# A change to a kernel

A Trainium2 kernel in raw Bass. Each change is traced through the code before it is run; then its result is given, and at the end why.

## The inputs

From the reference program:

~~~python
D_MODEL = 1024
BATCH = 1
SEQ = 256
DEPTH = 2
GRID_W = 64
CTX_LEN = 256
HEAD_DIM = 64
A_HEADS = (D_MODEL // HEAD_DIM) // 2
A_KV_HEADS = 2
A_WIDTH = A_HEADS * HEAD_DIM
B_HEADS = (D_MODEL // HEAD_DIM) // 2
B_WIDTH = B_HEADS * HEAD_DIM
DECAY_LORA = 64
ICLR_LORA = 64
GATE_LORA = 128
C_HEADS = D_MODEL // HEAD_DIM
C_KV_HEADS = 4
C_WIDTH = C_HEADS * HEAD_DIM
WINDOW = 128
Q_BLOCK = 128
D_FF = 2816
N_MOD = 9
ROPE_THETA = 10000.0
EPS = 1e-6
GN_EPS = 64e-5
NEG_BIG = -1e30
A_COLS = A_WIDTH + 2 * A_KV_HEADS * HEAD_DIM
A_SPLITS = (A_WIDTH, A_WIDTH + A_KV_HEADS * HEAD_DIM)
RWKV_COLS = 3 * B_WIDTH + 2 * DECAY_LORA + 2 * ICLR_LORA + GATE_LORA
RWKV_SPLITS = (B_WIDTH, 2 * B_WIDTH, 3 * B_WIDTH, 3 * B_WIDTH + 2 * DECAY_LORA,
               3 * B_WIDTH + 2 * DECAY_LORA + 2 * ICLR_LORA)
EVEN_COLS = A_COLS + RWKV_COLS
ODD_COLS = C_WIDTH + 2 * C_KV_HEADS * HEAD_DIM
ODD_SPLITS = (C_WIDTH, C_WIDTH + C_KV_HEADS * HEAD_DIM)
ATTN_QBLOCK = 128
def setup_inputs(seed=0):
    out = dict(first_inputs(seed))
    for name, value in second_inputs(seed + 1).items():
        if name != "x":
            out[name + "_2"] = value
    return out
def setup_inputs(seed=0):
    import zlib
    import numpy as np
    out = dict(_drawn_inputs(seed))
    spreads = {}
    factors = {'q_gain': 8.0,
     'k_gain': 8.0,
     'rwkv_w2': 4.206,
     'rwkv_k_k': 6.811,
     'rwkv_k_a': 4.948,
     'rwkv_gn_w': 8.0,
     'rwkv_gn_b': 8.0,
     'sink': 8.0,
     'l0_norm_2': 5.519,
     'l0_b_mod_2': 3.897,
     'l0_mla_q_norm_2': 8.0,
     'l0_mla_w_uq_2': 4.408,
     'l0_mla_kv_norm_2': 8.0,
     'l0_mlstm_conv_b_2': 64.0,
     'l0_mlstm_b_i_2': 63.922,
     'l0_mlstm_norm_2': 6.803,
     'l1_norm_2': 3.949,
     'l1_b_mod_2': 4.035,
     'l1_gla_norm_2': 8.0,
     'l1_na_rpb_2': 8.0}
    for name, (base, spread) in spreads.items():
        noise = np.random.default_rng([zlib.crc32(name.encode()), seed]).standard_normal(out[name].shape)
        drawn = base * np.exp(spread * noise) if base else spread * noise
        out[name] = __import__('jax').numpy.asarray(drawn.astype(out[name].dtype))
    for name, factor in factors.items():
        out[name] = (out[name] * factor).astype(out[name].dtype)
    return out
~~~

## The kernel

This version passes the check below. Parts that the changes do not touch are left out, as marked.

~~~python
from contextlib import ExitStack
import numpy as np
import concourse.bass as bass
from concourse import mybir
F32 = mybir.dt.float32
F32R = mybir.dt.float32r
I32 = mybir.dt.int32
ALU = mybir.AluOpType
ACT = mybir.ActivationFunctionType
AX = mybir.AxisListType
P = 128
D = 1024
KT = D // P
TC = 256
T = 2 * TC
TT = T // P
DFF = 2816
FT = DFF // P
GRID_W = 64
HD = 64
EPS, GN_EPS = 1e-6, 64e-5
NEG = -1e30
DECAY_C = float(np.exp(-0.5))
RING = 4
OUT_PARTS = (8, 7, 7)
# ... lines 26 to 29 left out
CTX, LAT, ALL = (0, TC), (TC, T), (0, T)
# ... lines 31 to 38 left out
TABLES = [("reset", T), ("ident64", HD), ("wmask", 2 * P), ("cosme", TC), ("sinme", TC), ("cosmo", TC), ("sinmo", TC), ("cosmk", TC),
          ("sinmk", TC)]
SMALL = [("w2", 512), ("a2", 512), ("g2", 512), ("wg", 256)]
def offsets(table):
    at, out = 0, {}
    for name, n in table:
        out[name] = (at, n)
        at += n
    return out, at
MOD_BATCHES = [(0, 16), (16, 60), (60, 80), (80, 124), (124, 144), (144, 188), (188, 192)]
LN_EXP = "natural_log_exp_and_others"
# ... lines 50 to 61 left out
SLABS = [("mods", MOD_BATCHES[0][1]), ffn_stage(0), ("even_in", 21), ("even_out", KT), ffn_stage(1), ffn_stage(2),
         ("odd_in", 12), ("odd_out", KT), ffn_stage(3), ("l0_in", 30), ("mla_up", 6), ("l0_out", KT), ("l1_in", 29),
         ("l1_out", KT)]
SLAB_AT, N_SLABS = offsets(SLABS)
MULTIPLIED = []
for stage, n in SLABS:
    MULTIPLIED += [(f"ffn_in{stage[-1]}", IN_SLABS), (f"ffn_out{stage[-1]}", OUT_SLABS)] if stage.startswith("ffn") else [(stage, n)]
DONE_AT, _ = offsets(MULTIPLIED)
# ... lines 70 to 78 stand in the diff
FFNS = [(ALL, 2 * KT), (ALL, 8 * KT), (ALL, 72 + 2 * KT), (LAT, 72 + 8 * KT)]
LINEARS = [("even_in", 21, 1), ("odd_in", 12, 4), ("l0_in", 30, 6), ("l1_in", 29, 7)]
LINEAR_RUNS = [[(13, ALL), (3, ALL), (3, ALL), (2, ALL)], [(8, LAT), (4, ALL)], [(30, ALL)], [(1, ALL), (4, ALL), (4, ALL), (4, LAT), (8, ALL), (8, LAT)]]
# ... lines 82 to 92 left out
def linear_copies_before(p, who):
    return 2 + sum((n + 1 - who) // 2 for _, n, _ in LINEARS[:p])
# ... lines 95 to 103 left out
    return sum(len(attention_pairs(which)) for which in ATTENTIONS[:a])
def build(nc, xin, ctx2, condrows, stream_k, stream_f, vecs, consts, tables, small, nabias, out):
    VO, NV = offsets(VECS)
    CO, NCST = offsets(CONSTS)
    TO, _ = offsets(TABLES)
    SO, NS = offsets(SMALL)
    with ExitStack() as ctx:
        def sb(name, shape):
            return ctx.enter_context(nc.sbuf_tensor(name, shape, F32))
        def sem(name):
            return ctx.enter_context(nc.semaphore(name))
        X = sb("residual_stream", [P, KT, T])
        with ExitStack() as shared:
            H_HI = shared.enter_context(nc.sbuf_tensor("input_hi", [P, KT, T], F32R))
            HID = shared.enter_context(nc.sbuf_tensor("hidden_hi_lo", [P, 44, T], F32R))
            shared.enter_context(nc.sbuf_tensor("hidden_work", [P, 6, T], F32))
            H_LO = shared.enter_context(nc.sbuf_tensor("input_lo", [P, KT, T], F32R))
            SPLIT = shared.enter_context(nc.sbuf_tensor("weights_hi_lo", [P, 2, 2, D], F32R))
# ... lines 122 to 125 left out
        ring = sb("weight_ring", [P, RING, D])
# ... lines 127 to 129 left out
        MODS = sb("modulation", [P, 192, 2])
# ... lines 131 to 136 left out
        banks = ctx.enter_context(nc.psum_tensor("bank", [P, 8, 512], F32))
        pb = [banks[:, i, :] for i in range(8)]
# ... lines 139 to 148 left out
        def TAB(name, i=0, n=None):
            first = {"cosme": "cosme", "sinme": "cosme", "cosmo": "cosme", "sinmo": "cosme", "cosmk": "cosme",
# ... lines 151 to 164 left out
        def segments(cols):
            return [(s, a, b) for s, (a, b) in enumerate((CTX, LAT)) if a >= cols[0] and b <= cols[1]]
# ... lines 167 to 173 left out
        slot_full = [sem(f"slot_full{i}") for i in range(RING)]
        slab_done = sem("slab_multiplied")
# ... lines 176 to 180 left out
        hi_ready = sem("weights_hi_ready")
        split_ready = sem("weights_lo_ready")
        first_ready = sem("first_weights_lo_ready")
        tables_loaded = sem("tables_loaded")
        squared = sem("tile_squared")
        squares_added = sem("squares_of_tiles_added")
        summed = sem("squares_summed")
# ... lines 188 to 194 stand in the diff
        hidden_hi = sem("hidden_tile_hi_ready")
        hidden_split = sem("hidden_tile_lo_ready")
        ffn_added = sem("ffn_tile_added")
        mixer_added = sem("mixer_tile_added")
# ... lines 199 to 209 left out
        mixer_ready = sem("mixer_output_ready")
        def take(pe, n, i=None, per=0):
# ... lines 212 to 241 stand in the diff
            act.wait_ge(vectors_loaded, 16)
            act.wait_ge(prepared, 1)
# ... lines 244 to 247 left out
            act.activation(EXTRA[:, :, :], EXTRA[:, :, :], ACT.Silu).then_inc(cond_ready, 1)
        def inputs_scalar(act):
# ... lines 250 to 256 stand in the diff
            dve.memset(epsb[:, 0:1], EPS)
            dve.memset(epsb[:, 1:2], HD * EPS)
# ... lines 259 to 267 left out
        def counted(i, c, step):
            return c if i is None else i * step + c
# ... lines 270 to 274 left out
        def mod_place(dve, lo, i=None):
            o = VO["bmod0"][0] + lo
            at = slice(lo, lo + 4) if i is None else bass.ds(i * 4 + lo, 4)
            bias = vec[:, o:o + 4] if i is None else vec[:, bass.ds(i * 4 + o, 4)]
# ... lines 279 to 282 left out
        def first_mods_tensor(pe):
            pe.wait_ge(columns_ready, 1)
            for n in range(FIRST_MODS):
# ... lines 286 to 295 left out
                mm.then_inc(slab_done, 1)
# ... lines 297 to 303 left out
        def first_mods_scalar(act):
            for u in range(FIRST_MODS // UNIT):
                act.wait_ge(slab_done, UNIT * (u + 1))
                if u:
                    act.wait_ge(mod_turned, u)
                act.activation(MOD_ROWS, pb[MOD_BANK][:, 0:TC], ACT.Copy).then_inc(mod_copied, 1)
# ... lines 310 to 314 left out
        def mods_vector(dve, b):
            lo, hi = MOD_BATCHES[b]
            dve.drain()
            for q in range(lo // KT, hi // KT):
                group = MODS[:, q * KT:(q + 1) * KT, :]
                if q in MOD_SCALES:
                    dve.tensor_scalar(group, group, 1.0, None, ALU.add)
                    if MOD_SCALES[q] is not None:
                        dve.drain()
                        dve.tensor_tensor(group, group, along(V(MOD_SCALES[q], 0, KT), 2), ALU.mult)
                if q in MOD_HALF_GATES:
# ... lines 326 to 337 stand in the diff
            act.activation(WORK[:, 0, a:b], pb[bank][:, a:b], ACT.Ln, bias=epsb[:, 0:1], scale=1.0 / D)
            act.drain()
            act.activation(pb[bank + 1][:, a:b], WORK[:, 0, a:b], ACT.Exp, scale=-0.5).then_inc(rooted, 1)
        NORMED = WORK[:, 12:20, :]
# ... lines 342 to 360 stand in the diff
            for kt in range(1, KT - 1):
                pool.wait_ge(squared, place * KT + kt + 1)
                pool.tensor_tensor(SQ[:, 0, a:b], SQ[:, 0, a:b], SQ[:, kt, a:b], ALU.add)
                pool.drain()
            pool.drain().then_inc(squares_added, 1)
        def sum_squares(pe, cols, bank, place):
            a, b = cols
            added = place in ADDED_PLACES
            if added:
                pe.wait_ge(squares_added, ADDED_PLACES.index(place) + 1)
                pe.matmul(pb[bank][:, a:b], V("ones", 0, P), SQ[:, 0, a:b], start=True, stop=False)
            for kt in range(KT - 1 if added else 0, KT):
                pe.wait_ge(squared, place * KT + kt + 1)
                mm = pe.matmul(pb[bank][:, a:b], V("ones", 0, P), SQ[:, kt, a:b], start=kt == 0, stop=kt == KT - 1)
# ... lines 375 to 411 stand in the diff
                                         in1=pb[bank + 1][:, a:b], op0=ALU.mult, op1=ALU.mult).then_inc(scaled, 1)
        def linear_tensor(pe, p, between=None):
# ... lines 414 to 450 stand in the diff
                run += steps
            if beside is not None:
                for _ in beside:
                    pass
        def linear_out(at, i, a, b):
            return BIG[:, at, a:b] if i is None else BIG[:, bass.ds(i * 4 + at, 1), a:b].rearrange("p o t -> p (o t)")
        def linear_scalar(act, p, beside=None):
            stage, n, _ = LINEARS[p]
            n0, p0 = SLAB_AT[stage][0], DONE_AT[stage][0]
# ... lines 460 to 466 stand in the diff
                                   scale=linear_scale(p, m)).then_inc(copied[0], 1)
            linear_steps(act, p, step, beside)
        def linear_vector(dve, p, beside=None):
            stage, n, _ = LINEARS[p]
# ... lines 471 to 477 stand in the diff
                    out = linear_out(linear_place(p, m), i, a, b)
                    if linear_scale(p, m) == 1.0:
                        dve.tensor_copy(out, pb[m % 4][:, a:b]).then_inc(copied[1], 1)
                    else:
                        dve.tensor_scalar(out, pb[m % 4][:, a:b], linear_scale(p, m), None, ALU.mult).then_inc(copied[1], 1)
            linear_steps(dve, p, step, beside)
        def all_copied(eng, p, who):
            eng.wait_ge(copied[who], linear_copies_before(p + 1, who))
        def add_tile(dve, cols, x, gate, bank, added):
            for s, p, q in segments(cols):
# ... lines 488 to 490 left out
        OUT_HI, OUT_LO = HID[:, 0:KT, :], HID[:, KT:2 * KT, :]
# ... lines 492 to 501 stand in the diff
                            pe.wait_ge(mixer_split, r * KT + n + 1)
                        mm = split_product(pe, pb[k][:, a:b], k, kt, OUT_HI[:, kt, a:b], OUT_LO[:, kt, a:b], n == 0,
                                           n == KT - 1)
                    mm.then_inc(slab_done, 1)
# ... lines 506 to 518 stand in the diff
            n0, p0, s0 = SLAB_AT[stage][0], DONE_AT[stage][0], SPLIT_AT[stage][0]
            for n, kt in enumerate(MIXER_ORDER[r]):
                dve.wait_ge(mixer_hi, r * KT + n + 1)
                dve.tensor_tensor(OUT_LO[:, kt, a:b], H[:, kt, a:b], OUT_HI[:, kt, a:b].bitcast(F32), ALU.subtract)\
                   .then_inc(mixer_split, 1)
            for m in range(KT):
                if m + 2 < KT:
                    split_lo(dve, m, n0 + m + 2, s0 + m + 3)
                dve.wait_ge(slab_done, p0 + m + 1)
                add_tile(dve, cols, X[:, m, :], MODS[:, gate + m, :], pb[m % 4], mixer_added)
        HIDDEN, GATE = WORK[:, 17:19, :], WORK[:, 19, :]
# ... lines 530 to 553 stand in the diff
                    pe.wait_ge(ffn_added, i * 4 + (f * KT + k + 1))
# ... lines 555 to 561 stand in the diff
                            mm = split_product(pe, pb[4 + k][:, a:b], s, q, HID[:, t, a:b], HID[:, FT + t, a:b], t == 0,
                                               t == FT - 1)
                            t += 1
                        mm.then_inc(slab_done, 1)
        def out_slabs(f):
            n0 = SLAB_AT[f"ffn{f}"][0]
            return [(n0 + ffn_slab(f, IN_SLABS + s), OUT_PARTS[s % len(OUT_PARTS)] * P) for s in range(OUT_SLABS)]
        def hidden_tile(t, i, a, b):
            return HID[:, t, a:b] if i is None else HID[:, bass.ds(i * 2 + t, 1), a:b].rearrange("p o t -> p (o t)")
        def ffn_scalar(act, f):
# ... lines 572 to 584 stand in the diff
                        act.activation(hidden_tile(t + j, i, a, b), HIDDEN[:, j, a:b], ACT.Copy).then_inc(hidden_hi, 1)
                    else:
                        act.wait_ge(hidden, counted(i, 1 + f * FT + t + j + 1, 2))
                        act.activation(GATE[:, a:b], pb[2 * j][:, a:b], ACT.Silu).then_inc(gated, 1)
# ... lines 589 to 604 stand in the diff
                        dve.drain()
# ... lines 606 to 614 stand in the diff
                        dve.tensor_tensor(hidden_tile(FT + t + j, i, a, b), HIDDEN[:, j, a:b],
                                          hidden_tile(t + j, i, a, b).bitcast(F32), ALU.subtract).then_inc(hidden_split, 1)
                    if mods_beside(f):
                        mod_product(dve, n + 2 * k + 3, k, i, 8)
                if mods_beside(f):
                    mod_place(dve, MOD_BATCHES[FFN_BATCHES[f]][0] + 2 * t, i)
# ... lines 621 to 623 left out
            lo, hi = MOD_BATCHES[FFN_BATCHES[f] + 1] if mods_beside(f) else (0, 0)
            if mods_beside(f):
                mods_vector(dve, FFN_BATCHES[f])
            for s in range(2, len(slabs) + 2):
# ... lines 628 to 636 left out
                if (s - 1) % len(OUT_PARTS) == 0:
                    kt = (s - 1) // len(OUT_PARTS) - 1
                    dve.wait_ge(slab_done, p1 + s - 1)
# ... lines 640 to 643 left out
                    ins.then_inc(ffn_added, 1)
# ... lines 645 to 665 left out
        def attend_tensor(pe, a):
# ... lines 667 to 673 left out
            for it in range(n + 3):
                if it < n:
# ... lines 676 to 679 left out
                    for b in range(2):
                        q, k, _ = attention_operands(which, t, b, qt)
# ... lines 682 to 705 left out
        def attend_vector(dve, a):
# ... lines 707 to 713 left out
            for it in range(n + 4):
                if it < n:
# ... lines 716 to 723 left out
                    if which == "na":
                        bias = WORK[:, 0:8, :].rearrange("p a (b k) -> p (a b) k", k=TC)[:, 2 * it:2 * it + 2, :]
# ... lines 726 to 764 left out
        def attend_scalar(act, a):
# ... lines 766 to 768 left out
            for it in range(n + 2):
                if it < n:
# ... lines 771 to 776 left out
                    if which == "odd":
                        first = 0 if qt == 3 else 1
                        act.activation(st[:, 2 + first:4, :], st[:, first:2, :], ACT.Exp)
                    for b in range(2):
                        ins = act.activation(PROBS[it % 2][:, b, 0:nk], pb[2 * (it % 2) + b][:, 0:nk], ACT.Exp,
                                             bias=st[:, 0, b:b + 1], accum_out=st[:, 4, b:b + 1])
# ... lines 783 to 881 left out
        def mla_heads_scalar(act):
# ... lines 883 to 885 left out
            for i in range(5):
                act.activation(WORK[:, i, :], BIG[:, i, :], ACT.Square).then_inc(qk_squared, 1)
# ... lines 888 to 895 left out
            for h in range(8):
                act.wait_ge(slab_done, UPD + h // 2 + 1)
                act.activation(WORK[:, h, :], pb[h][:, :], ACT.Copy, scale=96 ** -0.5).then_inc(q_copied, 1)
            act.wait_ge(slab_done, UPD + 5)
            for t in range(4):
                act.activation(WORK[0:HD, 8 + t, :], pb[t][0:HD, :], ACT.Copy)
                act.activation(EXTRA[HD:P, t, :], pb[t][HD:P, :], ACT.Copy).then_inc(k_copied, 1)
# ... lines 903 to 907 left out
            for t in range(4):
                act.activation(WORK[HD:P, 8 + t, :], BIG[HD:P, 29, :], ACT.Copy).then_inc(rope_spread, 1)
        def mla_heads_tensor(pe):
# ... lines 911 to 914 left out
            for i in range(5):
                bank, first, last = (0, 0, 2) if i < 3 else (1, 3, 4)
# ... lines 917 to 922 left out
            for n in range(4):
# ... lines 924 to 933 left out
                mm.then_inc(slab_done, 1)
            for n in range(2):
# ... lines 936 to 941 left out
                mm.then_inc(slab_done, 1)
# ... lines 943 to 948 left out
        def mla_heads_vector(dve):
# ... lines 950 to 954 left out
            dve.wait_ge(slab_done, UPD + 6)
# ... lines 956 to 962 left out
            dve.drain().then_inc(mq_rotated, 1)
# ... lines 964 to 970 stand in the diff
            all_copied(pe, 3, 1)
# ... lines 972 to 1004 left out
        FACTORS = [[WORK[:, 12 + i, :] for i in range(3)], [SPARE[:, i, :] for i in range(3)]]
# ... lines 1006 to 1015 left out
        kk_squared, kk_summed, kk_rooted, kk_ready = (sem(f"removal_key_{x}") for x in ("squared", "summed", "rms", "ready"))
# ... lines 1017 to 1023 left out
        x_ready, x_copied = sem("off_block_product_ready"), sem("off_block_product_copied")
# ... lines 1025 to 1033 left out
        def wkv_ahead_vector(dve):
            for i in range(15):
                dve.drain()
                if i % 2 == 0:
                    dve.wait_ge(copied[0], linear_copies_before(0, 0) + i // 2 + 1)
# ... lines 1039 to 1166 left out
            def turn(n, i, bank):
                for tt in range(TT):
                    mm = pe.transpose(pb[bank][:, tok(tt)], FACTORS[n % 2][i][:, tok(tt)], C("ident"))
                mm.then_inc(factors_turned, 1)
# ... lines 1171 to 1528 left out
        ACOL, EMCOL = (WORK[:, 10, i * TT * ROWS:(i + 1) * TT * ROWS].rearrange("p (t r) -> p t r", r=ROWS) for i in range(2))
# ... lines 1530 to 1762 left out
        out_squared, out_summed, out_rooted = (sem(f"readout_{x}") for x in ("squared", "summed", "rms_ready"))
# ... lines 1764 to 1909 left out
        def gla_tensor(pe):
# ... lines 1911 to 1941 left out
            def mix(g):
                early, late = (2, 3) if g < 2 else (3, 2)
# ... lines 1944 to 2021 left out
        def _(pe):
# ... lines 2023 to 2060 left out
            gain_norm_tensor(pe, 1)
        @block.vector
# ... lines 2063 to 2098 stand in the diff
            gla_vector(dve)
            readout_vector(dve, 1)
# ... lines 2101 to 2103 left out
        def _(act):
# ... lines 2105 to 2143 left out
        def load_table(pool, first, last, stage):
            a, b = TO[first][0], sum(TO[last])
            pool.wait_ge(slab_done, sum(DONE_AT[stage]))
            pool.dma_start(SPARE[:, :, :].rearrange("p a t -> p (a t)")[:, 3 * T:3 * T + b - a], tables[:, a:b])\
                .then_inc(tables_loaded, 16)
        @block.gpsimd
        def _(pool):
# ... lines 2151 to 2161 stand in the diff
            wkv_gpsimd(pool)
            first_splits_gpsimd(pool, "even_out")
            pool.wait_ge(mixer_ready, KT)
# ... lines 2165 to 2190 stand in the diff
        @block.sync
        def _(sp):
            sp.dma_start(vec[:, :], vecs).then_inc(vectors_loaded, 16)
            sp.dma_start(X[:, :, :], xin).then_inc(x_loaded, 16)
            def last_read(n):
                stage = [name for name, (at, _) in SLAB_AT.items() if at <= n][-1]
                q = n - SLAB_AT[stage][0]
                if stage.startswith("ffn"):
                    f = int(stage[-1])
                    slabs = [ffn_slab(f, s) for s in range(IN_SLABS + OUT_SLABS)]
                    each = 2 if mods_beside(f) else 1
# ... lines 2202 to 2215 stand in the diff
                    left, count, step = last_read(n - RING)
                    sp.wait_ge(left, count if i is None else i * step + count)
                sp.dma_start(ring[:, n % RING, 0:src.shape[-1]], src).then_inc(slot_full[n % RING], 16)
            row = 0
            for stage, count in SLABS:
                n = SLAB_AT[stage][0]
                first, looped = min(count, RING if n == 0 else 2 * RING), count
# ... lines 2223 to 2227 left out
                turns = (looped - first) // RING
# ... lines 2229 to 2246 left out
            sp.dma_start(out, X[:, :, TC:T]).then_inc(stored, 16)
# ... lines 2248 to 2292 left out
def lay_out(a):
# ... lines 2294 to 2305 left out
    def ffn(f, w_in, w_out):
        w_in = tiled(w_in.reshape(D, 2, FT, P).transpose(0, 2, 1, 3).reshape(D, 2 * DFF))
        slabs = [w_in[:2]]
        if mods_beside(f):
            lo, hi = MOD_BATCHES[2 * f + 1][0], MOD_BATCHES[2 * f + 2][1]
# ... lines 2311 to 2340 left out
        cols = np.concatenate([q, none(32)] if h % 2 == 0 else [q[64:], none(32), q[:64]])
# ... lines 2342 to 2376 left out
    bias = a["l1_na_rpb_2"][:, k // GRID_W - q // GRID_W + 7, np.clip(k % GRID_W - q % GRID_W + 15, 0, 30)]
    start = np.clip(q % GRID_W - 8, 0, GRID_W - 16)
    inside = (k % GRID_W >= start) & (k % GRID_W < start + 16)
    bias = np.where(inside, bias, np.float32(NEG))
    bias = np.stack([bias[2 * t + b, (qt - 2) * P:(qt - 1) * P] for t, qt in attention_pairs("na") for b in range(2)], 1)
# ... lines 2382 to 2401 left out
~~~

## The check

Each version is built for the chip and then run in the instruction-level simulator with its race detector on. The run must end, and the outputs must be finite and agree with the reference within bounds. A version can fail by a data race, a semaphore race, a deadlock, NaN or inf, wrong values, a read of memory that it has not written, or a refusal by the build. The simulator fills memory that was never written with NaN and refuses most reads of bytes that still belong to an earlier tile. The race detector takes semaphore waits and drains, with what follows from them, as order. Queue order serves between TensorE's matmuls and transposes, except in the row-tile case below; on another engine it does not order a compute instruction's write after an earlier compute instruction's read, whatever the distance. It also counts as data races, when nothing orders them, two engines on one PSUM bank and 32-partition quadrant, reads included; two matmuls from different row tiles of one tiling mode into one bank and quadrant; and two Pool instructions in which different Q7 cores both read or both write the same 16 partitions, the cores being counted from each operand's start partition. A wait on an engine's compute instruction covers its earlier compute instructions. Most reads of SBUF or PSUM bytes last written under another tensor's name are refused, padding included.

## Change 1, to the kernel above

~~~diff
--- before.py
+++ after.py
@@ -70,9 +70,13 @@
 SPLIT_AT, _ = offsets([(stage, n) for stage, (_, n) in DONE_AT.items()
                        if not stage.startswith(("mods", "mla_up"))])
 FIRST_SPLITS = [stage for stage in SPLIT_AT if not stage.startswith("ffn_out")]
-VECTOR_SPLIT_AT, _ = offsets([(stage, n - 2 if stage in FIRST_SPLITS else n) for stage, (_, n) in SPLIT_AT.items()])
-NORMS = [(ALL, 0, KT, 0, 0), (ALL, 3 * KT, 4 * KT, 0, 1), (ALL, 6 * KT, 7 * KT, 4, 2),
-         (ALL, 72, 72 + KT, 0, 3), (ALL, 72 + 3 * KT, 72 + 4 * KT, 0, 4), (LAT, 72 + 6 * KT, 72 + 7 * KT, 4, 5),
+def gpsimd_splits(stage):
+    return 0 if stage.startswith("ffn_out") else 2 if stage.endswith("_out") else 1
+FIRST_AT, _ = offsets([(stage, gpsimd_splits(stage)) for stage in FIRST_SPLITS])
+VECTOR_SPLIT_AT, _ = offsets([(stage, n - gpsimd_splits(stage)) for stage, (_, n) in SPLIT_AT.items()])
+EARLY = -1
+NORMS = [(ALL, 0, KT, 2, 0), (ALL, 3 * KT, 4 * KT, 2, 1), (ALL, 6 * KT, 7 * KT, 4, 2),
+         (ALL, 72, 72 + KT, 2, 3), (ALL, 72 + 3 * KT, 72 + 4 * KT, 2, 4), (LAT, 72 + 6 * KT, 72 + 7 * KT, 4, 5),
          (ALL, 144, 144 + KT, 2, 7), (ALL, 168, 168 + KT, 4, 8)]
 GAIN_NORMS = [("fgain", 0, 6), ("fn", 4, 9)]
 FFN_BATCHES = (1, 3, 5)
@@ -188,7 +192,7 @@
         rooted = sem("rms_ready")
         scaled = sem("tile_scaled")
         modulated = sem("tile_modulated")
-        input_split = sem("tile_split")
+        input_split = [sem("tile_split_by_vector"), sem("tile_split_by_gpsimd")]
         copied = [sem("tile_copied_by_scalar"), sem("tile_copied_by_vector")]
         gated = sem("gate_tile_silu")
         hidden = sem("hidden_tile_ready")
@@ -212,30 +216,47 @@
             full = 16 * (n // RING + 1)
             pe.wait_ge(slot_full[n % RING], full if i is None else i * (16 * per // RING) + full)
             return ring[:, n % RING, :]
+        EARLY_SPLIT = HID[:, 36:40, :].rearrange("p (h a) t -> p h (a t)", h=2)
+        def split_place(place):
+            return EARLY_SPLIT if place == EARLY else SPLIT[:, place % 2, :, :]
         def split_hi(act, place, n, words=D, i=None, per=0):
             w = take(act, n, i, per)
-            act.activation(SPLIT[:, place % 2, 0, 0:words], w[:, 0:words], ACT.Copy).then_inc(hi_ready, 1)
+            act.activation(split_place(place)[:, 0, 0:words], w[:, 0:words], ACT.Copy).then_inc(hi_ready, 1)
         def split_lo(eng, place, n, count, words=D, ready=split_ready):
             eng.wait_ge(hi_ready, count)
-            eng.tensor_tensor(SPLIT[:, place % 2, 1, 0:words], ring[:, n % RING, 0:words],
-                              SPLIT[:, place % 2, 0, 0:words].bitcast(F32), ALU.subtract).then_inc(ready, 1)
+            eng.tensor_tensor(split_place(place)[:, 1, 0:words], ring[:, n % RING, 0:words],
+                              split_place(place)[:, 0, 0:words].bitcast(F32), ALU.subtract).then_inc(ready, 1)
         def first_slab(stage, k):
             return SLAB_AT["ffn" + stage[-1] if stage.startswith("ffn") else stage][0] + k
-        def first_splits_scalar(act, stage):
+        def first_split_scalar(act, stage, k):
             names = list(SPLIT_AT)
             if stage != names[0]:
-                last = names[names.index(stage) - 1]
-                act.wait_ge(slab_done, sum(DONE_AT[last]))
-            for k in range(2):
-                split_hi(act, k, first_slab(stage, k))
+                at, n = DONE_AT[names[names.index(stage) - 1]]
+                act.wait_ge(slab_done, at + n - 1 if k == 0 and n % 2 == 0 else at + n)
+            split_hi(act, EARLY if k == 2 else k, first_slab(stage, k))
         def first_splits_gpsimd(pool, stage):
-            for k in range(2):
+            for k in range(gpsimd_splits(stage)):
                 split_lo(pool, k, first_slab(stage, k), SPLIT_AT[stage][0] + k + 1, D, first_ready)
+        def first_splits_vector(dve, stage):
+            for k in (1, 2):
+                split_lo(dve, EARLY if k == 2 else k, first_slab(stage, k), SPLIT_AT[stage][0] + k + 1)
+        def wait_input(pe, norm, kt):
+            pe.wait_ge(input_split[kt % 2], norm * KT // 2 + kt // 2 + 1)
+        def first_products(pe, stage, norm, cols):
+            a, b = cols
+            pe.wait_ge(first_ready, FIRST_AT[stage][0] + 1)
+            pe.wait_ge(split_ready, VECTOR_SPLIT_AT[stage][0] + 1)
+            for kt in range(KT):
+                wait_input(pe, norm, kt)
+                for m in range(2):
+                    mm = split_product(pe, pb[m][:, a:b], m, kt, H_HI[:, kt, a:b], H_LO[:, kt, a:b], kt == 0, kt == KT - 1)
+                    if kt == KT - 1:
+                        mm.then_inc(slab_done, 1)
         def split_product(pe, out, place, q, x_hi, x_lo, first, last):
-            w = slice(q * P, (q + 1) * P)
-            pe.matmul(out, SPLIT[:, place % 2, 0, w], x_hi, start=first, stop=False)
-            pe.matmul(out, SPLIT[:, place % 2, 0, w], x_lo, start=False, stop=False)
-            return pe.matmul(out, SPLIT[:, place % 2, 1, w], x_hi, start=False, stop=last)
+            w, weights = slice(q * P, (q + 1) * P), split_place(place)
+            pe.matmul(out, weights[:, 0, w], x_hi, start=first, stop=False)
+            pe.matmul(out, weights[:, 0, w], x_lo, start=False, stop=False)
+            return pe.matmul(out, weights[:, 1, w], x_hi, start=False, stop=last)
         def setup_scalar(act):
             act.sem_inc(copied[0], 2)
             act.sem_inc(gated, 2)
@@ -250,7 +271,6 @@
             act.wait_ge(x_loaded, 16)
         def setup_vector(dve):
             dve.sem_inc(copied[1], 2)
-            dve.sem_inc(split_ready, 2)
             dve.sem_inc(hidden, 2)
             dve.sem_inc(ffn_added, 4)
             dve.sem_inc(mixer_added, 4)
@@ -326,12 +346,25 @@
                     dve.tensor_scalar(group, group, 0.5, None, ALU.mult)
             dve.drain().then_inc(mods_ready, 1)
         SQ = WORK[:, 20:28, :]
-        def square_tiles(act, cols, x_ready, x0):
+        def square_tile(act, cols, kt, x_ready, x0):
             a, b = cols
-            for kt in range(KT):
-                if x_ready is not None:
-                    act.wait_ge(x_ready, x0 + kt)
-                act.activation(SQ[:, kt, a:b], X[:, kt, a:b], ACT.Square).then_inc(squared, 1)
+            if x_ready is not None:
+                act.wait_ge(x_ready, x0 + kt)
+            act.activation(SQ[:, kt, a:b], X[:, kt, a:b], ACT.Square).then_inc(squared, 1)
+        def last_squares(act, cols, x_ready, x0, stage):
+            early = KT - 1 if x_ready is ffn_added else 5
+            for kt in range(early, KT - 2):
+                square_tile(act, cols, kt, x_ready, x0)
+            if stage is not None:
+                first_split_scalar(act, stage, 0)
+            if early < KT - 1:
+                square_tile(act, cols, KT - 2, x_ready, x0)
+            act.preload_act_table_set(LN_EXP)
+            if stage is not None:
+                first_split_scalar(act, stage, 1)
+            square_tile(act, cols, KT - 1, x_ready, x0)
+            if stage is not None:
+                first_split_scalar(act, stage, 2)
         def root(act, cols, bank, place):
             a, b = cols
             act.wait_ge(summed, place + 1)
@@ -342,19 +375,31 @@
         def norm_scalar(act, n, stage, x_ready=None, x0=0):
             cols, shift, scale, bank, place = NORMS[n]
             a, b = cols
-            act.preload_act_table_set(LN_EXP)
-            square_tiles(act, cols, x_ready, x0)
+            if n in (0, 6):
+                act.preload_act_table_set(LN_EXP)
+                for kt in range(KT):
+                    square_tile(act, cols, kt, x_ready, x0)
+            else:
+                last_squares(act, cols, x_ready, x0, stage)
             root(act, cols, bank, place)
             if n == 0:
                 first_mods_scalar(act)
-            first_splits_scalar(act, stage)
+                for k in range(3):
+                    first_split_scalar(act, stage, k)
             act.wait_ge(mods_ready, (1, 2, 3, 4, 4, 5, 6, 6)[n])
             for kt in range(KT):
                 act.wait_ge(scaled, place * KT + kt + 1)
-                for s, p, q in segments(cols):
-                    ins = act.activation(H_HI[:, kt, p:q], NORMED[:, kt, p:q], ACT.Identity,
-                                         bias=MODS[:, shift + kt, s:s + 1])
-                ins.then_inc(modulated, 1)
+                if kt % 2:
+                    for s, p, q in segments(cols):
+                        act.activation(NORMED[:, kt, p:q], NORMED[:, kt, p:q], ACT.Identity,
+                                       bias=MODS[:, shift + kt, s:s + 1])
+                    act.drain()
+                    act.activation(H_HI[:, kt, a:b], NORMED[:, kt, a:b], ACT.Copy).then_inc(modulated, 1)
+                else:
+                    for s, p, q in segments(cols):
+                        ins = act.activation(H_HI[:, kt, p:q], NORMED[:, kt, p:q], ACT.Identity,
+                                             bias=MODS[:, shift + kt, s:s + 1])
+                    ins.then_inc(modulated, 1)
         ADDED_PLACES = [place for place in range(len(NORMS) + len(GAIN_NORMS)) if place not in (0, 7)]
         def add_squares_gpsimd(pool, cols, place):
             a, b = cols
@@ -375,37 +420,47 @@
             mm.then_inc(summed, 1)
         def norm_tensor(pe, n):
             sum_squares(pe, NORMS[n][0], NORMS[n][3], NORMS[n][4])
-        def norm_vector(dve, n):
+        def norm_vector(dve, n, stage):
             cols, shift, scale, bank, place = NORMS[n]
             a, b = cols
             if n == 0:
                 first_mods_vector(dve)
+            if n != 6:
+                first_splits_vector(dve, stage)
             dve.wait_ge(rooted, place + 1)
-            for kt in range(KT + 2):
+            for kt in range(KT + 1):
                 if kt < KT:
                     for s, p, q in segments(cols):
                         ins = dve.scalar_tensor_tensor(out=NORMED[:, kt, p:q], in0=X[:, kt, p:q],
                                                        scalar=MODS[:, scale + kt, s:s + 1], in1=pb[bank + 1][:, p:q],
                                                        op0=ALU.mult, op1=ALU.mult)
                     ins.then_inc(scaled, 1)
-                if kt >= 2:
-                    lo = kt - 2
+                if kt % 2:
+                    lo = kt - 1
                     dve.wait_ge(modulated, n * KT + lo + 1)
                     for s, p, q in segments(cols):
                         ins = dve.scalar_tensor_tensor(out=H_LO[:, lo, p:q], in0=NORMED[:, lo, p:q],
                                                        scalar=MODS[:, shift + lo, s:s + 1],
                                                        in1=H_HI[:, lo, p:q].bitcast(F32), op0=ALU.add, op1=ALU.subtract)
-                    ins.then_inc(input_split, 1)
+                    ins.then_inc(input_split[0], 1)
+            dve.wait_ge(input_split[1], (n + 1) * KT // 2)
+        def norm_gpsimd(pool, n):
+            a, b = NORMS[n][0]
+            for kt in range(1, KT, 2):
+                pool.wait_ge(modulated, n * KT + kt + 1)
+                pool.tensor_tensor(H_LO[:, kt, a:b], NORMED[:, kt, a:b], H_HI[:, kt, a:b].bitcast(F32), ALU.subtract)\
+                    .then_inc(input_split[1], 1)
         def gain_norm_scalar(act, g, x_ready, x0):
             _, bank, place = GAIN_NORMS[g]
-            act.preload_act_table_set(LN_EXP)
-            square_tiles(act, LAT, x_ready, x0)
+            last_squares(act, LAT, x_ready, x0, None if g else "l0_in")
             root(act, LAT, bank, place)
         def gain_norm_tensor(pe, g):
             sum_squares(pe, LAT, *GAIN_NORMS[g][1:])
         def gain_norm_vector(dve, g):
             gain, bank, place = GAIN_NORMS[g]
             a, b = LAT
+            if g == 0:
+                first_splits_vector(dve, "l0_in")
             dve.wait_ge(rooted, place + 1)
             for kt in range(KT):
                 dve.scalar_tensor_tensor(out=X[:, kt, a:b], in0=X[:, kt, a:b], scalar=V(gain, kt),
@@ -414,37 +469,48 @@
             stage, n, norm = LINEARS[p]
             def product(m, i, cols):
                 a, b = cols
-                c = VECTOR_SPLIT_AT[stage][0] + m + 1
+                c = VECTOR_SPLIT_AT[stage][0] + m
                 pe.wait_ge(split_ready, c if i is None else i * 4 + c)
                 c = linear_copies_before(p, m % 2) - 2 + m // 2 + 1
                 pe.wait_ge(copied[m % 2], c if i is None else i * 2 + c)
                 for kt in range(KT):
-                    if m == 0:
-                        pe.wait_ge(input_split, norm * KT + kt + 1)
-                    mm = split_product(pe, pb[m % 4][:, a:b], m, kt, H_HI[:, kt, a:b], H_LO[:, kt, a:b], kt == 0,
-                                       kt == KT - 1)
+                    mm = split_product(pe, pb[m % 4][:, a:b], EARLY if m == 2 else m, kt, H_HI[:, kt, a:b], H_LO[:, kt, a:b],
+                                       kt == 0, kt == KT - 1)
                 mm.then_inc(slab_done, 1)
-            pe.wait_ge(first_ready, 2 * FIRST_SPLITS.index(stage) + 2)
+            for who in range(2):
+                pe.wait_ge(copied[who], linear_copies_before(p, who) - 1)
+            first_products(pe, stage, norm, LINEAR_RUNS[p][0][1])
             run = 0
             for r, (steps, cols) in enumerate(LINEAR_RUNS[p]):
-                if steps // 4:
-                    with pe.Fori(0, steps // 4) as i:
+                m = max(run, 2)
+                while m < run + steps and m < 4:
+                    product(m, None, cols)
+                    m += 1
+                turns = max(0, run + steps - m) // 4
+                if turns:
+                    with pe.Fori(0, turns) as i:
                         for k in range(4):
-                            product(run + k, i, cols)
-                for m in range(run + steps // 4 * 4, run + steps):
-                    product(m, None, cols)
+                            product(m + k, i, cols)
+                for k in range(m + 4 * turns, run + steps):
+                    product(k, None, cols)
                 run += steps
                 if between is not None:
                     between(r)
         def linear_steps(eng, p, step, beside=None):
             n, run = LINEARS[p][1], 0
             for steps, cols in LINEAR_RUNS[p]:
-                turns = 0 if beside is not None else max(0, min(steps, n - 2 - run) // 4)
+                at = run
+                while at < run + steps and at < 4:
+                    step(at, None, cols)
+                    if beside is not None and at:
+                        next(beside, None)
+                    at += 1
+                turns = 0 if beside is not None else max(0, min(run + steps, n - 2) - at) // 4
                 if turns:
                     with eng.Fori(0, turns) as i:
                         for k in range(4):
-                            step(run + k, i, cols)
-                for m in range(run + 4 * turns, run + steps):
+                            step(at + k, i, cols)
+                for m in range(at + 4 * turns, run + steps):
                     step(m, None, cols)
                     if beside is not None and m:
                         next(beside, None)
@@ -460,7 +526,7 @@
             def step(m, i, cols):
                 a, b = cols
                 act.wait_ge(slab_done, p0 + m + 1 if i is None else i * 4 + (p0 + m + 1))
-                if i is not None or m + 2 < n:
+                if i is not None or 0 < m < n - 2:
                     split_hi(act, m, n0 + m + 2, D, i, 4)
                 if m % 2 == 0:
                     act.activation(linear_out(linear_place(p, m), i, a, b), pb[m % 4][:, a:b], ACT.Copy,
@@ -471,7 +537,7 @@
             n0, p0, s0 = SLAB_AT[stage][0], DONE_AT[stage][0], SPLIT_AT[stage][0]
             def step(m, i, cols):
                 a, b = cols
-                if i is not None or m + 2 < n:
+                if i is not None or 0 < m < n - 2:
                     split_lo(dve, m, n0 + m + 2, s0 + m + 3 if i is None else i * 4 + (s0 + m + 3))
                 if m % 2:
                     dve.wait_ge(slab_done, p0 + m + 1 if i is None else i * 4 + (p0 + m + 1))
@@ -492,10 +558,10 @@
         def residual_tensor(pe, r):
             stage, (a, b), _ = RESIDUALS[r]
             s0 = VECTOR_SPLIT_AT[stage][0]
-            pe.wait_ge(first_ready, 2 * FIRST_SPLITS.index(stage) + 2)
+            pe.wait_ge(first_ready, FIRST_AT[stage][0] + 2)
             with pe.Fori(0, KT // 4) as i:
                 for k in range(4):
-                    pe.wait_ge(split_ready, i * 4 + (s0 + k + 1))
+                    pe.wait_ge(split_ready, i * 4 + (s0 + k - 1))
                     pe.wait_ge(mixer_added, i * 4 + (r * KT + k + 1))
                     for n, kt in enumerate(MIXER_ORDER[r]):
                         if k == 0:
@@ -506,13 +572,17 @@
         def residual_scalar(act, r):
             stage, (a, b), _ = RESIDUALS[r]
             n0, p0 = SLAB_AT[stage][0], DONE_AT[stage][0]
-            first_splits_scalar(act, stage)
+            x0 = 4 + r * KT + 1
+            for k in range(2):
+                first_split_scalar(act, stage, k)
             for n, kt in enumerate(MIXER_ORDER[r]):
                 act.wait_ge(mixer_ready, r * KT + n + 1)
                 act.activation(OUT_HI[:, kt, a:b], H[:, kt, a:b], ACT.Copy).then_inc(mixer_hi, 1)
             for m in range(2, KT):
                 act.wait_ge(slab_done, p0 + m - 1)
                 split_hi(act, m, n0 + m)
+                if m >= 3:
+                    square_tile(act, (a, b), m - 3, mixer_added, x0)
         def residual_vector(dve, r):
             stage, cols, gate = RESIDUALS[r]
             a, b = cols
@@ -530,24 +600,29 @@
         def ffn_loop(eng, f, turn):
             n0, p0, turns = SLAB_AT[f"ffn{f}"][0], DONE_AT[f"ffn_in{f}"][0], FT // 2 - 1
             each = 2 if mods_beside(f) else 1
-            with eng.Fori(0, turns) as i:
-                turn(i, n0, p0, 0, each)
-            turn(None, n0 + 4 * each * turns, p0 + 4 * turns, 2 * turns, each)
+            turn(None, n0, p0, 0, each, True, False)
+            with eng.Fori(0, turns - 1) as i:
+                turn(i, n0 + 4 * each, p0 + 4, 2, each, False, False)
+            turn(None, n0 + 4 * each * turns, p0 + 4 * turns, 2 * turns, each, False, True)
         def ffn_tensor(pe, f):
             a, b = FFNS[f][0]
             stage = f"ffn_in{f}"
             norm, s0 = (0, 2, 3, 5)[f], VECTOR_SPLIT_AT[stage][0]
-            pe.wait_ge(first_ready, 2 * FIRST_SPLITS.index(stage) + 2)
-            with pe.Fori(0, FT // 2) as i:
+            pe.wait_ge(gated, f * FT + 1)
+            pe.wait_ge(hidden, f * FT + 1)
+            first_products(pe, stage, norm, (a, b))
+            def product(m, k, i, t):
+                pe.wait_ge(split_ready, counted(i, s0 + m, 4))
+                pe.wait_ge(hidden if k % 2 else gated, counted(i, f * FT + t + k // 2 + 1, 2))
+                for kt in range(KT):
+                    mm = split_product(pe, pb[k][:, a:b], EARLY if m == 2 else k, kt, H_HI[:, kt, a:b], H_LO[:, kt, a:b],
+                                       kt == 0, kt == KT - 1)
+                mm.then_inc(slab_done, 1)
+            product(2, 2, None, 0)
+            product(3, 3, None, 0)
+            with pe.Fori(0, FT // 2 - 1) as i:
                 for k in range(4):
-                    pe.wait_ge(split_ready, i * 4 + (s0 + k + 1))
-                    pe.wait_ge(hidden if k % 2 else gated, i * 2 + (f * FT + k // 2 + 1))
-                    for kt in range(KT):
-                        if k == 0:
-                            pe.wait_ge(input_split, norm * KT + kt + 1)
-                        mm = split_product(pe, pb[k][:, a:b], k, kt, H_HI[:, kt, a:b], H_LO[:, kt, a:b], kt == 0,
-                                           kt == KT - 1)
-                    mm.then_inc(slab_done, 1)
+                    product(4 + k, k, i, 2)
             s0 = VECTOR_SPLIT_AT[f"ffn_out{f}"][0]
             with pe.Fori(0, KT // 4) as i:
                 for k in range(4):
@@ -555,7 +630,7 @@
                     t = 0
                     for part, n in enumerate(OUT_PARTS):
                         s = len(OUT_PARTS) * k + part
-                        pe.wait_ge(split_ready, i * 4 * len(OUT_PARTS) + (s0 + s + 3))
+                        pe.wait_ge(split_ready, i * 4 * len(OUT_PARTS) + (s0 + s + 1))
                         for q in range(n):
                             if k == 0:
                                 pe.wait_ge(hidden_split, f * FT + t + 1)
@@ -572,13 +647,13 @@
             a, b = FFNS[f][0]
             slabs = out_slabs(f)
             p1 = DONE_AT[f"ffn_out{f}"][0]
-            def turn(i, n, p, t, each):
+            def turn(i, n, p, t, each, first, last):
                 for k in range(4):
                     j = k // 2
                     act.wait_ge(slab_done, counted(i, p + k + 1, 4))
-                    if i is None and k >= 2:
+                    if last and k >= 2:
                         split_hi(act, k, *slabs[k - 2])
-                    else:
+                    elif not first or k:
                         split_hi(act, k, n + each * k + 2, D, i, 4 * each)
                     if k % 2:
                         act.wait_ge(hidden, counted(i, 2 + f * FT + t + j + 1, 2))
@@ -589,16 +664,19 @@
             act.preload_act_table(ACT.Silu)
             if mods_beside(f):
                 condition_scalar(act, f)
-            act.wait_ge(input_split, ((0, 2, 3, 5)[f] + 1) * KT)
+            for who in range(2):
+                act.wait_ge(input_split[who], ((0, 2, 3, 5)[f] + 1) * KT // 2)
             ffn_loop(act, f, turn)
             for s in range(2, len(slabs)):
                 act.wait_ge(slab_done, p1 + s - 1)
                 split_hi(act, s, *slabs[s])
+                if s >= 5 and s % 3 == 2:
+                    square_tile(act, (a, b), s // 3 - 1, ffn_added, 4 + f * KT + 1)
         def ffn_vector(dve, f):
             (a, b), gate = FFNS[f]
             slabs, s0, s1 = out_slabs(f), SPLIT_AT[f"ffn_in{f}"][0], SPLIT_AT[f"ffn_out{f}"][0]
             n0, p1 = SLAB_AT[f"ffn{f}"][0], DONE_AT[f"ffn_out{f}"][0]
-            def turn(i, n, p, t, each):
+            def turn(i, n, p, t, each, first, last):
                 for k in range(4):
                     j = k // 2
                     if k % 2:
@@ -606,9 +684,9 @@
                         dve.wait_ge(slab_done, counted(i, p + k + 1, 4))
                         dve.wait_ge(gated, counted(i, 2 + f * FT + t + j + 1, 2))
                         dve.tensor_tensor(HIDDEN[:, j, a:b], GATE[:, a:b], pb[k][:, a:b], ALU.mult).then_inc(hidden, 1)
-                    if i is None and k >= 2:
+                    if last and k >= 2:
                         split_lo(dve, k, slabs[k - 2][0], s1 + k - 1, slabs[k - 2][1])
-                    else:
+                    elif not first or k:
                         split_lo(dve, k, n + each * k + 2, counted(i, s0 + 2 * t + k + 3, 4))
                     if k % 2:
                         dve.wait_ge(hidden_hi, counted(i, f * FT + t + j + 1, 2))
@@ -964,7 +1042,7 @@
             rotate(dve, [(BIG[:, 29, :], pb[0], TAB("cosmk"), TAB("sinmk"))], 1.0, WORK[:, 20:21, :], mk_turned)
             dve.drain().then_inc(heads_ready, 1)
         def na_heads_gpsimd(pool):
-            pool.wait_ge(modulated, 8 * KT)
+            pool.wait_ge(slab_done, DONE_AT["l1_in"][0] + 4)
             pool.dma_start(WORK[:, 0:8, :].rearrange("p a b -> p (a b)"), nabias).then_inc(nab_loaded, 16)
         def na_heads_tensor(pe):
             all_copied(pe, 3, 0)
@@ -2063,36 +2141,36 @@
         def _(dve):
             setup_vector(dve)
             dve.wait_ge(x_loaded, 16)
-            norm_vector(dve, 0)
+            norm_vector(dve, 0, "ffn_in0")
             ffn_vector(dve, 0)
             dve.wait_ge(consts_loaded, 16 * 2)
-            norm_vector(dve, 1)
+            norm_vector(dve, 1, "even_in")
             linear_vector(dve, 0, wkv_ahead_vector(dve))
             even_heads_vector(dve)
             attend_vector(dve, 0)
             wkv_vector(dve)
             wkv_readout_vector(dve)
             residual_vector(dve, 0)
-            norm_vector(dve, 2)
+            norm_vector(dve, 2, "ffn_in1")
             ffn_vector(dve, 1)
-            norm_vector(dve, 3)
+            norm_vector(dve, 3, "ffn_in2")
             ffn_vector(dve, 2)
-            norm_vector(dve, 4)
+            norm_vector(dve, 4, "odd_in")
             linear_vector(dve, 1)
             odd_heads_vector(dve)
             attend_vector(dve, 1)
             residual_vector(dve, 1)
-            norm_vector(dve, 5)
+            norm_vector(dve, 5, "ffn_in3")
             ffn_vector(dve, 3)
             gain_norm_vector(dve, 0)
-            norm_vector(dve, 6)
+            norm_vector(dve, 6, "l0_in")
             linear_vector(dve, 2)
             mla_heads_vector(dve)
             attend_vector(dve, 2)
             mlstm_vector(dve)
             readout_vector(dve, 0)
             residual_vector(dve, 2)
-            norm_vector(dve, 7)
+            norm_vector(dve, 7, "l1_in")
             linear_vector(dve, 3, gla_ahead_vector(dve))
             na_heads_vector(dve)
             attend_vector(dve, 3)
@@ -2151,11 +2229,13 @@
             pool.wait_ge(slab_done, 12)
             pool.dma_start(EXTRA[:, :, :], condrows[:, 0, :]).then_inc(cond_loaded, 16)
             first_splits_gpsimd(pool, "ffn_in0")
+            norm_gpsimd(pool, 0)
             pool.wait_ge(slab_done, FIRST_MODS + 2)
             pool.dma_start(cst[:, :], consts).then_inc(consts_loaded, 16)
             pool.dma_start(smallw[:, :], small).then_inc(consts_loaded, 16)
             add_squares_gpsimd(pool, NORMS[1][0], NORMS[1][4])
             first_splits_gpsimd(pool, "even_in")
+            norm_gpsimd(pool, 1)
             pool.wait_ge(consts_loaded, 16 * 2)
             wkv_keys(pool, 0)
             load_table(pool, "reset", "ident64", "even_in")
@@ -2165,26 +2245,32 @@
             pool.dma_start(EXTRA[:, :, :], condrows[:, 0, :]).then_inc(cond_loaded, 16)
             add_squares_gpsimd(pool, NORMS[2][0], NORMS[2][4])
             first_splits_gpsimd(pool, "ffn_in1")
+            norm_gpsimd(pool, 2)
             add_squares_gpsimd(pool, NORMS[3][0], NORMS[3][4])
             first_splits_gpsimd(pool, "ffn_in2")
+            norm_gpsimd(pool, 3)
             pool.wait_ge(mod_read, MOD_BATCHES[4][1] - FIRST_MODS)
             pool.dma_start(EXTRA[:, :, :], condrows[:, 1, :]).then_inc(cond_loaded, 16)
             add_squares_gpsimd(pool, NORMS[4][0], NORMS[4][4])
             first_splits_gpsimd(pool, "odd_in")
+            norm_gpsimd(pool, 4)
             load_table(pool, "wmask", "wmask", "odd_in")
             first_splits_gpsimd(pool, "odd_out")
             pool.wait_ge(scaled, 5 * KT)
             pool.dma_start(X[:, :, 0:TC], ctx2).then_inc(ctx2_loaded, 16)
             add_squares_gpsimd(pool, NORMS[5][0], NORMS[5][4])
             first_splits_gpsimd(pool, "ffn_in3")
+            norm_gpsimd(pool, 5)
             add_squares_gpsimd(pool, LAT, GAIN_NORMS[0][2])
             first_splits_gpsimd(pool, "l0_in")
+            norm_gpsimd(pool, 6)
             convolution_gpsimd(pool)
             load_table(pool, "cosme", "sinmk", "l0_in")
             spread_positions_gpsimd(pool)
             first_splits_gpsimd(pool, "l0_out")
             add_squares_gpsimd(pool, NORMS[7][0], NORMS[7][4])
             first_splits_gpsimd(pool, "l1_in")
+            norm_gpsimd(pool, 7)
             na_heads_gpsimd(pool)
             first_splits_gpsimd(pool, "l1_out")
             add_squares_gpsimd(pool, LAT, GAIN_NORMS[1][2])
@@ -2202,14 +2288,14 @@
                     if q not in slabs:
                         return mod_read, MOD_BATCHES[2 * f + 1][0] - FIRST_MODS + (q - 3) // 2 + 1, RING // each
                     s = slabs.index(q)
-                    if s < 2:
-                        return first_ready, 2 * FIRST_SPLITS.index(f"ffn_in{f}") + s + 1, 0
-                    s += VECTOR_SPLIT_AT[f"ffn_in{f}"][0] + 1
-                    return split_ready, s, RING // each
+                    if s == 0:
+                        return first_ready, FIRST_AT[f"ffn_in{f}"][0] + 1, 0
+                    return split_ready, VECTOR_SPLIT_AT[f"ffn_in{f}"][0] + s, RING // each
                 if stage in SPLIT_AT:
-                    if q < 2:
-                        return first_ready, 2 * FIRST_SPLITS.index(stage) + q + 1, 0
-                    return split_ready, VECTOR_SPLIT_AT[stage][0] + q + 1, RING
+                    by_gpsimd = gpsimd_splits(stage)
+                    if q < by_gpsimd:
+                        return first_ready, FIRST_AT[stage][0] + q + 1, 0
+                    return split_ready, VECTOR_SPLIT_AT[stage][0] + q - by_gpsimd + 1, RING
                 return slab_done, DONE_AT[stage][0] + q + 1, RING
             def load(n, src, i=None):
                 if n >= RING:
~~~

### Trace

1. Hunks in order:
   - Split constants: `gpsimd_splits`, `FIRST_AT`, `VECTOR_SPLIT_AT`, `EARLY`; norm banks 0 become 2.
   - `input_split` becomes two semaphores.
   - `EARLY_SPLIT` is `HID[:, 36:40, :]`, and split slab 2 goes there; `first_products` interleaves slabs 0 and 1 in banks 0 and 1.
   - `split_ready` loses its initial 2.
   - Squares move into the residual and ffn-out loops. Odd norm tiles are modulated in place, with their low part made by gpsimd.
   - The linear and ffn loops are re-peeled.
   - The `nabias` DMA waits on `slab_done`.
   - `last_read` follows the new counts.

2. Split counts. For an input stage, gpsimd makes slab 0 and vector makes slabs 1 onward, so slab m needs `VECTOR_SPLIT_AT + m`. `product` has exactly that (m=2: +2). For a residual, gpsimd makes 0 and 1; slab m needs +m-1, and the code has `s0 + k - 1`. For ffn_out, slab s needs `s0 + s + 1`, as written. The removed initial 2 matches the lowered constants. `hi_ready` still counts every slab: scalar issues 0, 1, 2, then step m≥1 issues m+2, and vector waits for `s0+m+3`.

3. Do SPLIT slots get overwritten early? Slab 3 goes to place 1 in step 1, after `slab_done` p0+2, so slab 1 is done. Slab 4 goes to place 0 in step 2, after p0+3, so slabs 0 and 2 are done. Across stages, k=0 may wait for only at+n-1 when n is even: the last slab n-1 then uses place 1, and slab n-2 is finished. For n=21 and 29 the last slab is in place 0 and the code waits for at+n. No early overwrite on these paths.

4. EARLY bytes: hi is tiles 36-37 and lo is 38-39, 1024 words each, a legal reshape. ffn_out reads HID tiles 36-39 as low tiles 14-17. The EARLY write uses k=2, which waits for `at + n`, the end of ffn_out. In ffn_in, the low tile at t=14 is written only after many `slab_done` waits, well past slab 2. Residual OUT_HI/OUT_LO use tiles 0-15.

5. HID shares bytes with BIG and WORK, whose placement is left out. The sizes 8+44+6+8+8 fit BIG at HID 0-29 and WORK 0-13 at HID 30-43, which makes EARLY WORK 6-9 and SQ the H_LO bytes. This is an inference, but the last `nabias` hunk agrees: WORK 0-7 is now loaded after four slabs of l1_in, when slab 2 has been multiplied. Root scratch WORK 0, NORMED 12-19 and SQ 20-27 miss WORK 6-9. Whether `wkv_ahead_vector`, `wkv_keys` or `convolution_gpsimd` touch WORK 6-9 before slab 2 is done cannot be read from the printed lines.

6. Early squares. In ffn_out, scalar does squares at s=5,8,...,23, kt 0..6, each waiting for `ffn_added` 4+f*8+1+kt. Vector adds kt=0 at s=4, kt=6 at s=22. At s=5 scalar waits for the add of s=4, which needs hi of slab 4, already issued. At s=23 it needs s=22. There is no cycle. kt=7 follows in `last_squares`; vector's s=25 add needs `slab_done` 24, which scalar no longer holds back.

7. In residuals, m=3..7 square kt 0..4; kt=4 needs vector's m=4, whose `split_lo` needs hi of slab 6, already issued. kt=5, k=0 split, kt=6, k=1, kt=7, k=2 follow. All eight tiles are squared once. H_LO is unread in ffn_out and in a residual, so SQ writes there meet no live operand; the `ffn_added` and `mixer_added` waits follow PE's last input products.

8. Norm 6: the gain norm issues the l0_in splits, `norm_scalar` takes the `n in (0, 6)` branch without splits, and `norm_vector` skips n=6. Each split is issued once. For n=0, vector finishes `first_mods_vector` before waiting for hi, and scalar finishes `first_mods_scalar` before issuing it, so no circle arises.

9. Norm pipeline. Vector at kt=1,3,5,7 makes low tiles 0,2,4,6 after scaling tile kt. Scalar's tile lo needs only `scaled` lo+1, so there is no deadlock. Gpsimd makes 1,3,5,7 after `modulated`. Scalar drains between the in-place Identity and the Copy, closing its read after write. `wait_input` wants norm*4+kt//2+1, which matches four increments each. All gpsimd operands are in SBUF.

10. May NORMED be overwritten while gpsimd reads it? HIDDEN and GATE share slots 17-19. Vector ends with `dve.wait_ge(input_split[1], (n + 1) * KT // 2)`, and `ffn_scalar` waits for both semaphores before Silu. Linear copies by scalar follow `slab_done`, which needs all inputs.

11. PSUM. With bank 2 for the sum and bank 3 for the root, vector reads bank 3 while PE writes banks 0 and 1: disjoint. PE writes bank 2 or 3 only after `first_products` has waited for the fourth `input_split[0]`, which vector raises after scaling tile 7. The Trainium skill's PSUM page asks for guards by bank and quadrant; this wait is one. Interleaved groups lie in separate banks, so their start flags do not clear each other. Reuse of banks 0 and 1 by `first_products` is covered by its first `input_split[0]` wait: Vector raises it after its own earlier reads and after waiting for Scalar's `modulated`. Norm 0 holds its root in bank 3 during the first modulation products; `MOD_BANK` is left out.

12. Loops. ffn runs a first turn, nine looped turns with t=2, and a last one with t=20. Slab 6 under `each`=2 is n0+8+2=n0+10, the interleaved index 2*6-2. PE does 2+2+10*4=44 slabs. `mod_place` starts at lo+4 in the loop. Even_in: 0,1 | 2,3 | two turns 4-11 | 12. L1_in's first run of 1 leaves m=1 to `first_products` with ALL, as its second run has; that run then does 2,3,4. `linear_steps` for l0_in peels 0-3, runs six turns to 27, then 28 and 29.

13. Ring release: input slab 0 by `first_ready` FIRST_AT+1, slab s by `split_ready` V+s; residual slabs 0,1 by `first_ready`, slab q by V+q-1. Step 0 is only for q=0, which is released by an unlooped load. All increments of each of these semaphores come from one engine.

14. No fault follows from the printed lines. The riskiest new access is the EARLY write over HID 36-39, closed by `act.wait_ge(slab_done, ... at + n)` before and by the moved `nabias` wait after. What remains is the unprinted users of those WORK bytes and `MOD_BANK`. The forecast is a pass.

Verdict before the run: it passes the check (chance of passing: 80 in 100).

### Result

The version passed the check. It also gave the right result on a Trainium2 chip.

## Why change 1 passed

A near version failed with a data race:

~~~text
PsumBankConflict: PSUM bank conflict (core 0): PE WRITE(bank) and the earlier DVE READ(bank) both use PSUM bank 1, partitions 0-31, and nothing orders them: the earlier instruction is DVE instruction #22 and engine PE is only synchronized with DVE instructions through #18.
[cut]
~~~

From that version to this one:

~~~diff
--- before.py
+++ after.py
@@ -76,6 +76,6 @@
 VECTOR_SPLIT_AT, _ = offsets([(stage, n - gpsimd_splits(stage)) for stage, (_, n) in SPLIT_AT.items()])
 EARLY = -1
-NORMS = [(ALL, 0, KT, 0, 0), (ALL, 3 * KT, 4 * KT, 0, 1), (ALL, 6 * KT, 7 * KT, 4, 2),
-         (ALL, 72, 72 + KT, 0, 3), (ALL, 72 + 3 * KT, 72 + 4 * KT, 0, 4), (LAT, 72 + 6 * KT, 72 + 7 * KT, 4, 5),
+NORMS = [(ALL, 0, KT, 2, 0), (ALL, 3 * KT, 4 * KT, 2, 1), (ALL, 6 * KT, 7 * KT, 4, 2),
+         (ALL, 72, 72 + KT, 2, 3), (ALL, 72 + 3 * KT, 72 + 4 * KT, 2, 4), (LAT, 72 + 6 * KT, 72 + 7 * KT, 4, 5),
          (ALL, 144, 144 + KT, 2, 7), (ALL, 168, 168 + KT, 4, 8)]
 GAIN_NORMS = [("fgain", 0, 6), ("fn", 4, 9)]
@@ -444,4 +444,5 @@
                                                        in1=H_HI[:, lo, p:q].bitcast(F32), op0=ALU.add, op1=ALU.subtract)
                     ins.then_inc(input_split[0], 1)
+            dve.wait_ge(input_split[1], (n + 1) * KT // 2)
         def norm_gpsimd(pool, n):
             a, b = NORMS[n][0]
~~~

The change is most exposed in `first_products`. After only the first `wait_input`, PE runs `for m in range(2)` and writes banks 0 and 1. Vector meanwhile keeps scaling tiles with `in1=pb[bank + 1][:, p:q]`. In the near version, NORMS entries 0, 1, 3 and 4 had bank 0, so that operand was bank 1: PE's write for `m` = 1 met Vector's reads for later tiles. The message names this: "PE WRITE(bank)" and "DVE READ(bank)" on "PSUM bank 1", with PE synchronized only through #18 while the reader is #22. Likely #18 raised the first `input_split[0]` and #22 scales tile 3; the message prints neither operand.

Here those entries have bank 2, so the root is in bank 3 (norms 2, 5 and 7 use bank 5). PE reaches banks 2 and 3 only after `first_products` has waited for all four `input_split[0]` increments, and Vector raises the fourth after scaling tile 7.

The kernel before the change kept its root in bank 1 safely: product `m` = 0, in bank 0, waited for all eight `input_split` increments before `m` = 1 wrote bank 1.

The deciding rule is the message's: two engines on one bank and quadrant need order. The Trainium skill's PSUM page says the same, reads included, and reports a hardware error and wrong data, so the near fault is real on a chip (that version not run there).

The trace in hindsight. Step 11 settled the near version's printed conflict: root bank 3 against product banks 0 and 1, then the fourth `input_split[0]` before banks 2 and 3. It did not show how bank 0 would have failed.

Step 13 is false in "Step 0 is only for q=0": `last_read` returns 0 for every `q < by_gpsimd`, so for q = 0 and 1 in the residual stages.

Step 5 inferred the BIG and WORK placement. Steps 11 and 12 lean on the unprinted `MOD_BANK` and `ffn_slab`, and step 13 on the unprinted split of looped loads. The pass settles for this kernel that the unprinted users of the EARLY bytes and of `MOD_BANK` do not collide in the check.

To carry over. When matmul groups are interleaved so that a second PSUM bank is written after the first input tile, check whether another engine still reads that bank for later tiles; the old order of groups may have been its only guard.
